# A change to a kernel

A Trainium2 kernel in Tile. Each change is traced through the code before it is run; then its result is given, and at the end why.

## The inputs

From the reference program:

~~~python
D_MODEL = 1024
BATCH = 1
SEQ = 512
DEPTH = 1
N_META = 16
BLOCK_Q = 128
RMS_EPS = 1e-6
MLA_HEADS = 16
MLA_Q_RANK = 256
MLA_KV_RANK = 128
MLA_NOPE_DIM = 64
MLA_ROPE_DIM = 32
MLA_V_DIM = 64
MLA_WIDTH = MLA_HEADS * MLA_V_DIM
MLA_SCALE = 1.0 / math.sqrt(MLA_NOPE_DIM + MLA_ROPE_DIM)
ROPE_THETA = 10000.0
FOX_HEADS = 16
FOX_HEAD_DIM = 64
FOX_WIDTH = FOX_HEADS * FOX_HEAD_DIM
FOX_SCALE = 1.0 / math.sqrt(FOX_HEAD_DIM)
IN_SPLITS = (MLA_Q_RANK, MLA_KV_RANK, MLA_ROPE_DIM, MLA_WIDTH,
             FOX_WIDTH, FOX_WIDTH, FOX_WIDTH, FOX_HEADS, FOX_WIDTH,
             D_MODEL, D_MODEL)
IN_WIDTH = sum(IN_SPLITS)
kernel_name = 'hybrid_mla_fox_gated_merge'
_drawn_inputs = setup_inputs
def setup_inputs(seed: int = 0) -> dict:
    key = jax.random.key(seed)
    ks = jax.random.split(key, 13)
    f32 = jnp.float32
    def gain(k, n):
        return 1.0 + 0.1 * jax.random.normal(k, (DEPTH, n), f32)
    def dense(k, fan_in, fan_out):
        return jax.random.normal(k, (DEPTH, fan_in, fan_out), f32) * fan_in ** -0.5
    return {
        'x': jax.random.normal(ks[0], (BATCH, SEQ, D_MODEL), f32),
        'meta_tokens': jax.random.normal(ks[1], (N_META, D_MODEL), f32),
        'pre_norm_g': gain(ks[2], D_MODEL),
        'w_in': dense(ks[3], D_MODEL, IN_WIDTH),
        'fox_forget_b': jax.random.uniform(ks[4], (DEPTH, FOX_HEADS), f32, 1.0, 4.0),
        'mla_q_norm_g': gain(ks[5], MLA_Q_RANK),
        'mla_kv_norm_g': gain(ks[6], MLA_KV_RANK),
        'w_uq': dense(ks[7], MLA_Q_RANK, MLA_HEADS * (MLA_NOPE_DIM + MLA_ROPE_DIM)),
        'w_ukv': dense(ks[8], MLA_KV_RANK, MLA_HEADS * (MLA_NOPE_DIM + MLA_V_DIM)),
        'w_br_mla': dense(ks[9], MLA_WIDTH, D_MODEL),
        'w_br_fox': dense(ks[10], FOX_WIDTH, D_MODEL),
        'w_out': dense(ks[11], D_MODEL, D_MODEL),
        'post_norm_g': gain(ks[12], D_MODEL),
    }
def setup_inputs(seed=0):
    import zlib
    import numpy as np
    out = dict(_drawn_inputs(seed))
    spreads = {}
    factors = {}
    for name, (base, spread) in spreads.items():
        noise = np.random.default_rng([zlib.crc32(name.encode()), seed]).standard_normal(out[name].shape)
        drawn = base * np.exp(spread * noise) if base else spread * noise
        out[name] = __import__('jax').numpy.asarray(drawn.astype(out[name].dtype))
    for name, factor in factors.items():
        out[name] = (out[name] * factor).astype(out[name].dtype)
    return out
~~~

## The kernel

This version passes the check below. Parts that the changes do not touch are left out, as marked.

~~~python
import math
from contextlib import ExitStack, nullcontext
import numpy as np
import concourse.bass as bass
import concourse.tile as tile
from concourse import mybir
from concourse.masks import make_identity
from concourse._compat import with_exitstack
F32 = mybir.dt.float32
F32R = mybir.dt.float32r
F16 = mybir.dt.float16
BF16 = mybir.dt.bfloat16
# ... lines 13 to 18 left out
D = 1024
S = 512
META = 16
L = S + META
NH = 16
KD = D // 128
# ... lines 25 to 29 left out
HD = 64
THETA = 10000.0
O_CQ, O_ZM, O_FQ, O_FK, O_FV, O_F, O_ZF, O_GA, O_GB = 0, 416, 1440, 2464, 3488, 4512, 4528, 5552, 6576
NSM = R_Q + R_KV + ROPE + NH
SC_MLA = 1.0 / math.sqrt(NOPE + ROPE)
SC_FOX = 4.0 / math.sqrt(HD)
NEG = -1.0e30
PSCALE = 512.0
GRP = ((0, 1, 2), (3,))
SF_STEP = 272
# ... lines 40 to 46 stand in the diff
@with_exitstack
def block_kernel(ctx: ExitStack, tc: tile.TileContext, x, meta_tokens, pre_norm_g, w_in, fox_forget_b,
                 mla_q_norm_g, mla_kv_norm_g, w_uq, w_ukv, w_br_mla, w_br_fox, w_out, post_norm_g,
                 rope_tok, rope_pe, out):
    nc = tc.nc
    x2 = x[0]
    out2 = out[0]
    win = w_in[0].rearrange("(k p) f -> p k f", p=128)
    wout = w_out[0].rearrange("(k p) f -> p k f", p=128)
    wbr = [w_br_mla[0].rearrange("(k p) f -> p k f", p=128), w_br_fox[0].rearrange("(k p) f -> p k f", p=128)]
    wuq = w_uq[0].rearrange("(k p) f -> p k f", p=128)
    wukv = w_ukv[0]
    const = ctx.enter_context(tc.tile_pool(name="const", bufs=1))
    dram = ctx.enter_context(tc.tile_pool(name="dram", bufs=1, space=DRAM))
# ... lines 61 to 65 left out
    uTh, uTl = [const.tile([128, KD, L], F32R, tag=f"token{n}", name=n) for n in ("uTh", "uTl")]
    hTh, hTl = (const.tile([128, KD, ROW16 + L - META], F16, tag=f"token{n}", name=n)[:, :, ROW16 - META :] for n in ("hTh", "hTl"))
    spread = const.tile([128, 128], BF16, tag="spread", name="spread")
    nc.gpsimd.memset(spread, 2.0 ** -14)
    su = const.tile([128, 16], F32, tag="su", name="su")
    padp = ctx.enter_context(tc.tile_pool(name="padp", bufs=1, side="right"))
# ... lines 72 to 74 left out
    wp = ctx.enter_context(tc.tile_pool(name="wp", bufs=3))
# ... lines 76 to 78 left out
    behind, lead, exps, held, first, halved, lowered = [], [], [], [], [], {}, {}
# ... lines 80 to 86 left out
        nc.tensor.matmul(*a, **k)
    def tps(*a):
        nc.tensor.transpose(*a)
    def split_lo(eng, lo, src, hi):
        return eng.tensor_tensor(out=lo, in0=src, in1=f32(hi), op=ALU.subtract)
    loads, more = [0], [None]
    def wload(srcs, room=None):
        uid[0] += 1
        u = uid[0]
# ... lines 96 to 103 stand in the diff
        parts = []
        for src in srcs:
            dims = src.shape[1:]
            w = int(np.prod(dims))
            names = "abcd"[: len(dims)]
            pat = f"p ({' '.join(names)}) -> p {' '.join(names)}"
            rv = raw[:, n : n + w].rearrange(pat, **{c: d for c, d in zip(names, dims)})
            dma(rv, src)
# ... lines 112 to 124 stand in the diff
            split_lo(low[0], wl[:, :n], raw[:, :n], wh[:, :n])
        return [(wh[:, o : o + w], wl[:, o : o + w]) for o, w in parts]
    def wunit(srcs):
        return wsplit(wload(srcs))
    def weights(srcs, wrap, up=0):
        st = {}
        def load():
            if "l" not in st:
                st["l"] = wload(srcs())
        def get():
            load()
            return wrap(wsplit(st["l"], up))
        get.load = load
        return get
    scp = ctx.enter_context(tc.tile_pool(name="scp", bufs=6))
    scale_bank = [None]
    def scales(ws):
        st = {}
        def peak(j):
            raw = ws[j].load()[1]
            if "sc" not in st:
                st["sc"] = scp.tile([128, 16], F32, tag="sc", name=f"sc{ws[0].src and uid[0]}")
            mp = st["sc"][:, 0:2].bitcast(BF16)[:, j : j + 1]
            tc.keep_in_program_order(nc.vector.tensor_reduce(out=mp, in_=raw, op=ALU.max, axis=AX.X, apply_absolute_value=True))
        def run_():
# ... lines 150 to 152 left out
            for w in ws:
                w.peak()
            sc, n = st["sc"], len(ws)
            ps = scale_bank[0](f"scale{uid[0]}")[:, 0:n]
            mm(ps, spread, sc[:, 0:2].bitcast(BF16)[:, 0:n], start=True, stop=True)
            t, inv, r = (sc[:, o : o + n] for o in (3, 7, 11))
            with tc.high_priority(offset=200):
# ... lines 160 to 162 left out
                nc.gpsimd.tensor_scalar(out=r, in0=t, scalar1=su[:, 5:6], scalar2=1.0, op0=ALU.mult, op1=ALU.mult)
            for j, w in enumerate(ws):
                w.s, w.r = inv[:, j : j + 1], r[:, j : j + 1]
        for j, w in enumerate(ws):
            w.scale, w.at = run_, j
            w.lift = lambda j=j: peak(j)
    class Halved:
        def __init__(self, src, room=None):
            self.src, self.room, self.ld, self.seen, self.scale, self.made = src, room, None, False, None, None
        def load(self):
            if self.ld is None:
                self.ld = wload([self.src()], self.room)
            return self.ld
        def peak(self):
            if not self.seen:
                self.seen = True
                self.lift()
        def __call__(self):
            if self.made is not None:
                return self.made
            if self.scale is None:
# ... lines 184 to 190 stand in the diff
            with tc.issue_after(held[0]) if held else nullcontext():
# ... lines 192 to 200 stand in the diff
        h, l = (t.rearrange("p (k f) -> p k f", k=nk) for t in part)
        return (lambda k: h[:, k, :]), (lambda k: l[:, k, :])
    def passes(ps, wh, wl, ah, al, nk, sl):
        n = 0
        for k in range(nk):
            for w, a in ((wh, ah), (wh, al), (wl, ah)):
                mm(ps, w(k), a(k)[:, sl], start=(n == 0), stop=(n == 3 * nk - 1))
                n += 1
    thp = ctx.enter_context(tc.tile_pool(name="thp", bufs=5, side="right"))
    cctx = ExitStack()
    cqk = cctx.enter_context(tc.tile_pool(name="cqk", bufs=1))
    cTh, cTl = (cqk.tile([128, 3, ROW + L - META], F32R, tag=n, name=n)[:, :, ROW - META :] for n in ("cTh", "cTl"))
    accp = ctx.enter_context(tc.tile_pool(name="accp", bufs=3, space=PSUM))
# ... lines 214 to 216 left out
    def unit(name, getw, act, nk, sls, done, banks=None):
# ... lines 218 to 223 left out
        for i, sl in enumerate(sls):
            n = sl.stop - sl.start
            for k in range(nk):
                def fn(i=i, sl=sl, k=k, n=n):
                    if "b" not in st:
                        st["b"] = prep()
                        for load in getattr(out[0][1], "nxt", ()):
                            load()
# ... lines 232 to 234 left out
                    (wh, wl), (ah, al) = st["w"], act(k)
                    for q, (w, a) in enumerate(((wh, ah), (wh, al), (wl, ah))):
# ... lines 237 to 241 left out
        if hasattr(getw, "load"):
            out[0][1].load = getw.load
# ... lines 244 to 255 left out
    def win_w(off, i, room=None):
        return Halved(lambda: win[:, :, off + 128 * i : off + 128 * i + 128], room)
    def run(steps):
        for _, fn in steps:
            fn()
    fctx = ExitStack()
    hlp = fctx.enter_context(tc.tile_pool(name="hlp", bufs=2))
    fx = fctx.enter_context(tc.tile_pool(name="fx", bufs=1))
# ... lines 264 to 266 left out
    def hl_done(key, n, w, getw=None):
        def done(i, ps):
# ... lines 269 to 273 left out
            with tc.high_priority(offset=30), tc.issue_after(normed[0]) if key == ("q", 0, 0) else nullcontext():
                hi, lo = hl[:, 0, o : o + w_], hl[:, 1, o : o + w_]
                halved[key, i] = (nc.scalar.activation(hi, ps, AF.Copy, scale=getw.r) if getw else nc.scalar.copy(hi, ps)).ins
            with tc.high_priority(offset=30):
                lowered[key, i] = (nc.vector.scalar_tensor_tensor(out=lo, in0=ps, scalar=getw.r, in1=f32(hi), op0=ALU.mult,
                                                                  op1=ALU.subtract) if getw else split_lo(nc.vector, lo, ps, hi)).ins
        return done
    def q_fox(pr):
        w = win_w(O_FQ, pr)
        return unit(f"fq{pr}", w, u_act, KD, REAL, hl_done(("q", 1, pr), S, S, w))
    def k_fox(pr):
        w = win_w(O_FK, pr)
        return unit(f"fk{pr}", w, u_act, KD, ALLT, hl_done(("k", 1, pr), L, HALF, w), keybank[0])
    lctx = ExitStack()
    with ExitStack() as ph:
        pa = ph.enter_context(tc.tile_pool(name="pa", bufs=2))
        pa1 = ph.enter_context(tc.tile_pool(name="pa1", bufs=1))
        pal = lctx.enter_context(tc.tile_pool(name="pal", bufs=1, side="right"))
        ppt = ph.enter_context(tc.tile_pool(name="ppt", bufs=2, space=PSUM))
        pps = ph.enter_context(tc.tile_pool(name="pps", bufs=2, space=PSUM, side="right"))
# ... lines 294 to 297 left out
        def load_h(t):
            pool, tag = (wp, "wraw") if t < 3 else (pa, "ht")
# ... lines 300 to 303 left out
            elif t < 4:
# ... lines 305 to 308 left out
        g8 = pa1.tile([KD, 128], F32, tag="g8", name="g8")
        nc.sync.dma_start(g8, pre_norm_g[0].rearrange("(k p) -> k p", p=128))
        gcol = pa1.tile([128, KD], F32, tag="gcol", name="gcol")
        load_h(1)
        wsh = pa1.tile([128, KD, NSM], F32R, tag="wsh", name="wsh")
        wsl = pa1.tile([128, KD, NSM], F32R, tag="wsl", name="wsl")
        wsr = []
        nsm0 = NSM - NH
        for c in range(4):
            r = pa.tile([128, 2, NSM], F32, tag="wsr", name=f"wsr{c}", bufs=4)
# ... lines 319 to 323 left out
        def small_lo(c, eng):
            cs = slice(2 * c, 2 * c + 2)
            return eng.tensor_tensor(out=wsl[:, cs, :], in0=wsr[c], in1=f32(wsh[:, cs, :]), op=ALU.subtract)
# ... lines 327 to 338 left out
        def rstd(dst, ss, n, epsc, rows, pin=lambda ins: ins):
            pin(nc.scalar.activation(dst, ss, AF.Sqrt, bias=eps_t[:rows, epsc : epsc + 1], scale=1.0 / n))
            pin(nc.vector.reciprocal(dst, dst))
        nc.vector.tensor_reduce(out=su[0:KD, 8:9].bitcast(BF16)[:, 0:1], in_=g8, op=ALU.max, axis=AX.X, apply_absolute_value=True)
        hns, sts, pts0, squared = {}, {}, {}, {}
        def squares(t, pin):
            rows = 128 if t < 4 else META
            ht = hts[t]
            hn = hns[t] = pa.tile([128, D], F32, tag="hn", name=f"hn{t}", bufs=3)
            st1 = sts[t] = pa.tile([128, 16], F32, tag="st1", name=f"st1_{t}")
            if t == 0:
                for i, sl in enumerate(halves):
                    pin(nc.scalar.activation(hn[:, sl], ht[:, sl], AF.Square, accum_out=st1[:, 2 + i : 3 + i]))
                pin(nc.vector.tensor_scalar(out=st1[:, 0:1], in0=st1[:, 2:3], scalar1=1.0 / D, scalar2=EPS, op0=ALU.mult,
                                            op1=ALU.add))
                pin(nc.scalar.activation(st1[:, 1:2], st1[:, 3:4], AF.Sqrt, bias=st1[:, 0:1], scale=1.0 / D))
# ... lines 355 to 358 left out
        def scaled(t, pin):
            rows = 128 if t < 4 else META
            for sl in halves if t == 0 else [slice(0, D)]:
                pin(nc.vector.tensor_scalar(out=hns[t][:rows, sl], in0=hts[t][:rows, sl], scalar1=sts[t][:rows, 1:2],
                                            scalar2=None, op0=ALU.mult))
# ... lines 364 to 372 left out
        def turned(t, lo, ks, pin):
            rows, d0 = (128, META + 128 * t) if t < 4 else (META, 0)
            for k in ks:
                src = pts0[t, k // 4][:, k % 4, :rows]
                hi, gk = (uTh if t < 2 else hTh)[:, k, d0 : d0 + rows], gcol[:, k : k + 1]
                if lo:
                    pin(nc.vector.scalar_tensor_tensor(out=uTl[:, k, d0 : d0 + rows], in0=src, scalar=gk, in1=f32(hi) if t < 2 else hi,
                                                       op0=ALU.mult, op1=ALU.subtract))
                else:
                    pin(nc.scalar.activation(hi, src, AF.Copy, scale=gk))
        def turned_all(t):
            rows, d0 = (128, META + 128 * t) if t < 4 else (META, 0)
            for half in range(2):
                um = pa.tile([128, 4, 16], F32, tag="um", name=f"um{t}_{half}")
                ks, ts = slice(4 * half, 4 * half + 4), slice(d0, d0 + rows)
                nc.vector.tensor_tensor(out=um, in0=pts0[t, half][:, :, :rows], op=ALU.mult,
# ... lines 389 to 392 left out
                nc.gpsimd.tensor_tensor(out=hTl[:, ks, ts], in0=um, in1=hTh[:, ks, ts], op=ALU.subtract)
        def widened(t, half, lo):
            ks, ts = slice(4 * half, 4 * half + 4), slice(META + 128 * t, META + 128 * t + 128)
            if lo:
# ... lines 397 to 399 left out
        def narrowed(t):
            ts = slice(META + 128 * t, META + 128 * t + 128)
            rest = pa.tile([128, D], F32, tag="hn", name=f"rest{t}", bufs=3).rearrange("p (k s) -> p k s", k=KD)
            nc.gpsimd.tensor_copy(hTh[:, :, ts], f32(uTh[:, :, ts]))
            nc.gpsimd.tensor_tensor(out=rest, in0=f32(uTh[:, :, ts]), in1=hTh[:, :, ts], op=ALU.subtract)
            nc.gpsimd.tensor_tensor(out=hTl[:, :, ts], in0=rest, in1=f32(uTl[:, :, ts]), op=ALU.add)
        psms = {}
        def small(t, which, ks=range(KD)):
# ... lines 408 to 412 left out
            for k in ks:
                for q, (u, w) in enumerate(((uTh, wsh), (uTl, wsh), (uTh, wsl))):
                    if q in which:
                        mm(psms[t][:rows, q0:NSM], u[:, k, ts], w[:, k, q0:], start=(k == 0 and q == 0),
                           stop=(k == KD - 1 and q == 2))
        def back(t):
# ... lines 419 to 424 left out
            for a, b, i in both:
                squared[t] = nc.scalar.activation(sm[:rows, a:b], psm[:rows, a:b], AF.Square, scale=su[:rows, 3 + i : 4 + i],
                                                  accum_out=st2[:rows, i : i + 1]).ins
            tm = [pa.tile([128, 2, 16], F32, tag="tm", name=f"tm{t}"), psm[:, NSM : NSM + 32].rearrange("p (c f) -> p c f", c=2)]
            for i in range(2):
                for cs in range(2):
                    nc.vector.tensor_tensor(out=tm[i][:rows, cs], in0=psm[:rows, k0 + 16 * i : k0 + 16 * i + 16],
                                            in1=rt[:rows, t, 2 * i + cs], op=ALU.mult)
# ... lines 433 to 435 left out
            nc.scalar.activation(sm[:rows, k0 + 32 :], psm[:rows, k0 + 32 : NSM], AF.Copy, scale=su[:rows, 1:2])
            for a, b, i in both:
                nc.vector.scalar_tensor_tensor(out=sm[:rows, a:b], in0=psm[:rows, a:b], scalar=st2[:rows, 2 + i : 3 + i],
                                               in1=gq[:rows, a:b], op0=ALU.mult, op1=ALU.mult)
            return sm
        def latent(t, sm):
            rows, d0, q0 = (128, META + 128 * t, 0) if t < 4 else (META, 0, R_Q)
            k0 = R_Q + R_KV
            pc = pps.tile([128, 4, 128], F32, tag="pc", name=f"pc{t}", bufs=1)
# ... lines 445 to 456 left out
        ph.enter_context(order)
# ... lines 458 to 463 left out
        tps(gps[:, 0, 0:KD], g8, ident[0:KD, 0:KD])
        squares(0, pin)
        scaled(0, pin)
        mm(gps[:, 1, 0:1], spread[0:KD], su[0:KD, 8:9].bitcast(BF16)[:, 0:1], start=True, stop=True)
        pin(nc.vector.tensor_single_scalar(out=su[:, 0:1].bitcast(I32), in_=gps[:, 1, 0:1].bitcast(I32), scalar=0x7F800000,
                                           op=ALU.bitwise_and))
        pin(nc.vector.tensor_scalar(out=su[:, 1:2], in0=su[:, 0:1], scalar1=2.0 ** -100, scalar2=32.0, op0=ALU.max, op1=ALU.mult))
        pin(nc.vector.reciprocal(su[:, 2:3], su[:, 1:2]))
        pin(nc.vector.tensor_scalar(out=gcol, in0=gps[:, 0, 0:KD], scalar1=su[:, 2:3], scalar2=None, op0=ALU.mult))
        for c, f in ((3, R_Q ** -0.5), (4, R_KV ** -0.5), (5, 0.5)):
            nc.gpsimd.tensor_scalar(out=su[:, c : c + 1], in0=su[:, 1:2], scalar1=f, scalar2=None, op0=ALU.mult)
# ... lines 475 to 481 left out
        turned(0, 0, range(KD), pin)
        small(0, (0,), range(2))
        turn(1)
        turned(0, 1, range(KD), pin)
        pin(small_lo(0, nc.gpsimd))
        turned(1, 0, range(KD), pin)
        turned(1, 1, range(KD), pin)
# ... lines 489 to 492 left out
        small(0, (0, 1), range(6, KD))
        small(1, (0, 1), range(6, KD))
        for c in (1, 2, 3):
            pin(small_lo(c, nc.vector))
        nc.gpsimd.tensor_scalar(out=rt, in0=rt, scalar1=su[:, 1:2], scalar2=1.0, op0=ALU.mult, op1=ALU.mult)
        nc.gpsimd.tensor_scalar(out=gq, in0=gq, scalar1=su[:, 1:2], scalar2=1.0, op0=ALU.mult, op1=ALU.mult)
# ... lines 499 to 510 left out
        turned(2, 0, range(KD), free)
        for half in range(2):
            widened(2, half, 0)
        turned(2, 1, range(KD), free)
# ... lines 515 to 517 left out
        three, first_half, second_half = (0, 1, 2), range(KD // 2), range(KD // 2, KD)
# ... lines 519 to 536 left out
        fq_.scale()
# ... lines 538 to 549 left out
        run(qk[:7])
        latent(3, sms[3])
        nc.scalar.activation(fa[:, 0], fT, AF.Abs)
        nc.scalar.activation(fa[:, 0], fa[:, 0], AF.Exp, scale=-1.0)
        nc.scalar.activation(fa[:, 0], fa[:, 0], AF.Ln, bias=1.0)
        nc.gpsimd.tensor_scalar(out=fa[:, 1], in0=fT, scalar1=-1.0 / SC_FOX, scalar2=0.0, op0=ALU.mult, op1=ALU.max)
        nc.vector.scalar_tensor_tensor(out=fa[:, 1], in0=fa[:, 0], scalar=1.0 / SC_FOX, in1=fa[:, 1], op0=ALU.mult, op1=ALU.add)
        early = [win_w(O_FV, 0), win_w(O_GB, 0)]
        scales(early)
        for w in early:
            w.load()
        run(qk[7:13])
        for w in early:
            w.peak()
        early[0].scale()
        early[0]()
        run(qk[13:])
# ... lines 567 to 577 left out
    def gate_unit(room=None, w=None):
        i, br = gates.pop(0)
        w = w or win_w((O_GA, O_GB)[br], i, room)
        def done(_, ps):
            if len(ths) % 7 > 4:
                ths[i, br] = thx[0].tile([128, S], F32, tag="thx", name=f"th{i}{br}")
            else:
                ths[i, br] = thp.tile([128, L], F32, tag="th", name=f"th{i}{br}")[:, 0:S]
            nc.scalar.activation(ths[i, br], ps, AF.Tanh, scale=w.r)
        return unit(f"pg{i}{br}", w, u_act, KD, REAL, done)
    with ExitStack() as att:
# ... lines 589 to 595 stand in the diff
            return lambda name: stp.tile([128, 512], F32, tag=tag, name=name)
        def ov_bank(name):
            return ovp.tile([128, 512], F32, tag="ov", name=name)
        def two(tag):
            return lambda name: bank(tag + name[-1])(name)
        keybank[0] = lambda name: bank("b0")(name) if name[-1] == "0" else acc(name)
        cb = [[thp.tile([128, L], F32, tag="th", name=f"cb{n}{h}") for h in range(2)] for n in "pm"]
        QP = ac.tile([128, S], F32R, tag="QP", name="QP")
        maskt = ac.tile([128, L + 16], BF16, tag="maskt", name="maskt")
        nc.gpsimd.memset(maskt, 0.0)
        nc.gpsimd.affine_select(out=maskt[:, 400:L], in_=maskt[:, 400:L], pattern=[[-1, 128]], base=0,
                                channel_multiplier=1, compare_op=ALU.is_ge, fill=NEG)
# ... lines 608 to 616 left out
        masks, normed, whole = [], [], []
        wuqh = wuq.rearrange("p k (h e) -> p k h e", e=NOPE + ROPE)
        def load_qp(pr):
            dma(f32(QP), qpe_dram[2 * pr : 2 * pr + 2].rearrange("h i x f s -> (h i x f) s"))
        def q_mla(pr):
            ld = []
            def load():
                if not ld:
                    ld.append(wload([wuq[:, :, 192 * pr : 192 * pr + 192], wukv[:, 256 * pr : 256 * pr + 256]]))
# ... lines 626 to 632 stand in the diff
                    with tc.issue_after(behind[0]) if behind else nullcontext():
                        nc.scalar.copy(to(wh), src)
                for src, to in cuts:
                    split_lo(nc.gpsimd, to(wl), src, to(wh))
                w = mw[pr] = [(wh[:, o : o + 128], wl[:, o : o + 128]) for o in range(0, 512, 128)]
                return (lambda k: w[k][0]), (lambda k: w[k][1])
            get.load = load
            halves = hl_done(("q", 0, pr), S, S)
            def q_done(i, ps):
# ... lines 642 to 645 left out
        def pe_unit(g):
            def room():
# ... lines 648 to 651 left out
            def results(x):
                if g == 0:
                    return gT[x][:, 4:6]
                return room()[x][:, 2:4]
            if g == 0:
                nc.sync.dma_start(room()[0][:, 0:2], rope_pe)
            out = []
            w = {}
            def half(xi, ws=None):
                if ws:
                    w[0] = ws
                return (lambda k: w[0][2 * xi + k][0]), (lambda k: w[0][2 * xi + k][1])
            def srcs():
                if g:
                    tc.keep_in_program_order(nc.sync.dma_start(room()[0][:, 0:2], rope_pe))
                return [wuqh[:, k, 8 * g : 8 * g + 8, NOPE + 16 * x : NOPE + 16 * x + 16]
                        for x in range(2) for k in range(2)]
            for xi in range(2):
                get = (lambda: half(1)) if xi else weights(srcs, lambda ws: half(0, ws))
                def done(i, ps, xi=xi):
                    r0, tt = room()
                    for cs in range(2):
                        nc.vector.tensor_tensor(out=tt[:, 2 * xi + cs], in0=ps, in1=r0[:, cs], op=ALU.mult)
                out += unit(f"ppe{g}{xi}", get, cq_act, 2, REAL, done)
            def rest(x):
                tt, rr = room()[1], results(x)
                with nullcontext() if g else tc.issue_after(masks[0]):
                    nc.gpsimd.tensor_tensor(out=tt[:, x], in0=tt[:, x], in1=tt[:, 3 - x], op=(ALU.subtract, ALU.add)[x])
                hi, lo = rr[:, 0], rr[:, 1]
                nc.gpsimd.tensor_copy(hi.bitcast(F32R), tt[:, x])
                split_lo(nc.gpsimd, lo.bitcast(F32R), tt[:, x], hi)
# ... lines 683 to 697 left out
        def v_unit(br, pr):
# ... lines 699 to 702 left out
            else:
                get, nk, act = early[0] if not pr else win_w(O_FV, pr), KD, u_act
            def done(i, ps):
                if i == 0:
                    st["sc"] = aw.tile([128, 16], F32, tag="vsc", name=f"vsc{br}{pr}", bufs=4)
# ... lines 708 to 715 left out
                nc.vector.tensor_scalar(out=sc[:, 2:3], in0=sc[:, 2:3], scalar1=2.0 ** -100, scalar2=2.0 ** -14,
                                        op0=ALU.max, op1=ALU.mult)
                nc.vector.reciprocal(sc[:, 3:4], sc[:, 2:3])
                if br:
                    nc.gpsimd.tensor_scalar(out=sc[:, 4:5], in0=sc[:, 2:3], scalar1=get.r, scalar2=2.0 / PSCALE, op0=ALU.mult,
                                            op1=ALU.mult)
                else:
                    nc.gpsimd.tensor_scalar(out=sc[:, 4:5], in0=sc[:, 2:3], scalar1=1.0 / PSCALE, scalar2=None, op0=ALU.mult)
                lead = st["ps"][:, 0:META]
                nc.scalar.activation(vh[:, 0, 0:64].rearrange("p (r c) -> p r c", c=32)[:, :, 0:META],
                                     lead.unsqueeze(1).broadcast_to([128, 2, META]), AF.Copy, scale=sc[:, 3:4])
                parts = [(vh[:, 0, 64 : 64 + META], lead, vh[:, 0, 0:META])]
                for q, p in enumerate((st["ps"][:, META:], ps)):
                    p = p.rearrange("p (j c) -> p j c", c=128)
                    hi, lo = (vh[:, 4 * q + 1 : 4 * q + 5].rearrange("p (j l) c -> p j l c", l=2)[:, :, l] for l in range(2))
                    nc.scalar.activation(hi, p, AF.Copy, scale=sc[:, 3:4])
                    parts.append((lo, p, hi))
                for lo, p, hi in parts:
                    nc.vector.scalar_tensor_tensor(out=lo, in0=p, scalar=sc[:, 3:4], in1=hi, op0=ALU.mult, op1=ALU.subtract)
# ... lines 735 to 739 left out
        def z_unit(br, pr):
            w = win_w((O_ZM, O_ZF)[br], pr)
            def done(i, pz):
                sil = aw.tile([128, S], F32, tag="sil", name=f"sil{br}{pr}")
                with tc.high_priority(offset=60), nullcontext() if pr or not br else tc.issue_after(normed[0]):
                    ins = nc.scalar.activation(sil, pz, AF.Tanh, scale=w.r)
                    nc.vector.scalar_tensor_tensor(out=sil, in0=sil, scalar=1.0, in1=pz, op0=ALU.add, op1=ALU.mult)
# ... lines 747 to 750 left out
                nc.gpsimd.tensor_scalar(out=sc[:, 5:6], in0=w.r, scalar1=sc[:, 4:5], scalar2=1.0, op0=ALU.mult, op1=ALU.mult)
            room = ov_bank if br and not pr else None
            return unit(f"z{br}{pr}", w, u_act, KD, REAL, done, room)
        def attention(br, pr):
            scale = (SC_MLA, SC_FOX)[br]
            three_first = (br, pr) == stages[0]
            nm_ = f"{br}{pr}"
            q, k = hls["q", br, pr], hls["k", br, pr]
            def sets(h, b, c0, w):
# ... lines 760 to 777 left out
            def evict(places):
                for b, c0, w, o, ps in places:
                    for h in range(2):
                        nb = sums["nb"][:, h, b : b + 1]
                        for a, e, in1 in added(h, b, c0, c0 + w):
                            with tc.high_priority(offset=100):
                                ins = nc.vector.tensor_tensor_reduce(
                                    out=sf_of(h, b)[:, a:e], in0=ps[h][:, o + a - c0 : o + e - c0],
                                    in1=in1, scale=-scale, scalar=3.0e38 if a == 0 else nb,
                                    op0=ALU.add, op1=ALU.min, accum_out=nb)
                return ins.ins
            def scores():
                for t in ("nb", "su", "ri"):
                    sums[t] = aw.tile([128, 2, 4], F32, tag=t, name=f"{t}{nm_}")
                for g in range(2):
                    sfs[g] = aw.tile([128, 2, (2 * SF_STEP + 400, L)[g]], F32, tag=f"sf{g}", name=f"sf{nm_}{g}", bufs=1)
                for rooms, parts in (([acc, acc], ((1, 0, 272, 0), (3, 0, CUT, 272))),
                                     ([bank("b0"), bank("b1")], ((0, 0, 144, 0), (3, CUT, L - CUT, 144))),
                                     ([bank("c0"), bank("c1")], ((2, 0, 400, 0),))):
                    ps = [room(f"st{nm_}{parts[0][0]}{h}") for h, room in enumerate(rooms)]
                    own = []
                    for b, c0, w, o in parts:
                        own.append((b, c0, w, o, ps))
                        for i, ops in enumerate(zip(*(sets(h, b, c0, w) for h in range(2)))):
# ... lines 802 to 806 left out
                        evict(own)
                if three_first:
                    whole[:] = [evict([p_ for p_ in places if p_[0] < 3])]
                exponentials((1, 0, 2) if three_first else (1, 0, 2, 3))
            def exponentials(bs):
                with tc.high_priority(offset=60):
                    for b in bs:
                        for h in range(2):
                            sf = sf_of(h, b)
# ... lines 816 to 822 stand in the diff
                    b0, nb_ = GRP[g][0], len(GRP[g])
                    su, ri = (sums[t][:, :, b0 : b0 + nb_] for t in ("su", "ri"))
                    if not (three_first and g):
                        inv = inverse(su, ri)
                    if three_first and g == 0:
                        with tc.issue_after(inv):
                            evict([p_ for p_ in places if p_[0] == 3])
                    mt = aw.tile([128, 2, nb_, META], F32, tag=f"mt{g}", name=f"mt{nm_}{g}", bufs=1)
                    src = sfs[g][:, :, 0 : SF_STEP * nb_].rearrange("p h (b c) -> p h b c", b=nb_)[:, :, :, 0:META]
                    dst = pn[g][:, 0 : PN_STEP * nb_].rearrange("p (b t) h c -> p h b t c", b=nb_)[:, :, :, 0]
                    nc.gpsimd.tensor_tensor(out=mt, in0=src, in1=ri.unsqueeze(3).broadcast_to([128, 2, nb_, META]),
                                            op=ALU.mult)
                    hi, lo, hi2 = (dst[:, :, :, 32 * i : 32 * i + META] for i in range(3))
                    nc.gpsimd.tensor_copy(hi, mt)
                    lead[:] = [nc.gpsimd.tensor_tensor(out=lo, in0=mt, in1=hi, op=ALU.subtract).ins]
                    nc.gpsimd.tensor_copy(hi2, mt)
                    def parts(b, h):
                        sf = sf_of(h, b)[:, META:].rearrange("p (j c) -> p j c", c=128)
                        t0 = PN_STEP * (b % 3) + 1
                        hi, lo = (pn[g][:, t0 : t0 + 2 * b + 2, h].rearrange("p (j l) c -> p j l c", l=2)[:, :, i]
                                  for i in range(2))
                        return sf, hi, lo, sums["ri"][:, h, b : b + 1]
                    def high(b, h):
                        sf, hi, _, rib = parts(b, h)
                        normed[:] = [nc.scalar.activation(hi, sf, AF.Copy, scale=rib).ins]
                    def lower(b, h):
                        sf, hi, lo, rib = parts(b, h)
                        nc.vector.scalar_tensor_tensor(out=lo, in0=sf, scalar=rib, in1=hi, op0=ALU.mult, op1=ALU.subtract)
                    early = three_first and g == 0
                    for b in GRP[g]:
                        if early and b == GRP[g][-1]:
# ... lines 854 to 857 left out
                            inv = inverse(*(sums[t][:, :, 3:4] for t in ("su", "ri")))
# ... lines 859 to 870 left out
            def values():
# ... lines 872 to 880 left out
                nc.vector.scalar_tensor_tensor(out=gT[br][:, pr, :], in0=po, scalar=vsc[br, pr][:, 5:6], in1=sils[br, pr],
                                               op0=ALU.mult, op1=ALU.mult)
# ... lines 883 to 891 left out
        def masked_bias():
            for h in range(2):
                plain, masked = cb[0][h], cb[1][h]
                with tc.issue_after(lead[0]) if lead else nullcontext():
                    nc.gpsimd.tensor_copy(masked[:, 0:META], plain[:, 0:META])
                    masks[:] = [nc.gpsimd.affine_select(out=masked[:, META:].rearrange("p (b c) -> p b c", c=128),
                                            in_=plain[:, META:].rearrange("p (b c) -> p b c", c=128),
                                            pattern=[[0, 4], [-1, 128]], base=0, channel_multiplier=1,
                                            compare_op=ALU.is_ge, fill=NEG).ins]
        def in_order():
            written[0] = True
        stages = [(br, pr) for pr in range(NH // 2) for br in (1, 0)]
        vts = {}
        def feed(br, pr):
            q = (q_mla, q_fox)[br](pr)
            k = (k_mla, k_fox)[br](pr)
            v, vts[br, pr] = v_unit(br, pr)
            return q, k, v
        def ahead(steps):
            fns = [fn for _, fn in steps if hasattr(fn, "load")]
            for n, fn in enumerate(fns):
                fn.nxt = [f.load for f in fns[n + 1 : n + 4] if not hasattr(f, "halved")]
        v, vts[1, 0] = v_unit(1, 0)
# ... lines 915 to 918 left out
        begun = g[4:]
        zs = {pr: (z_unit(1, pr), z_unit(0, pr)) for pr in range(NH // 2)}
        feeds = {n: feed(*stages[n]) for n in range(1, len(stages))}
        last_gates = [gate_unit() for _ in range(3)]
        tail = gate_unit()
        after = [gate_unit() for _ in range(2)]
        def halves_of(units):
            ws = [u[0][1].halved for u in units]
            scales(ws)
            return ws
        sets = [halves_of(((tail, *after) if n + 1 == len(stages) else zs[pr + 1]) if not br else feeds[n + 2] if n + 2 < len(stages) else last_gates)
                for n, (br, pr) in enumerate(stages)]
        first_z = halves_of(zs[0])
        def call(*fns):
            return [(0, fn) for fn in fns]
        def loads_of(ws):
            return call(*[w.load for w in ws])
        fills, middles = [], []
        for si, (br, pr) in enumerate(stages):
            last = si + 1 == len(stages)
            ws = sets[si]
# ... lines 940 to 955 stand in the diff
            fills.append(fill)
        ahead(opening + sum(fills, []) + tail)
        for w in first_z:
            w.load()
        run(pe0)
        sums_out[:] = bias(0)
        behind.clear()
        for r in (64, 32, 96):
            nc.sync.dma_start(f32(KP[0][r : r + ROPE]), f32(KP[0][0:ROPE]))
# ... lines 965 to 967 left out
        gT += [const.tile([128, KD, S], F32, tag=f"tokenuT{n}", name=f"gT{i}") for i, n in enumerate("hl")]
        for w in first_z:
            w.peak()
        run(opening[len(pe0) : -4])
        first_z[0].scale()
        first_z[0]()
        for w in sets[0]:
            w.load()
        behind[:] = [halved[("k", 1, 0), 1]]
        run(opening[-4:])
        behind.clear()
        late = []
        for si, (br, pr) in enumerate(stages):
            last = si + 1 == len(stages)
            sc, n0, n1, va = attention(br, pr)
            fill = fills[si]
# ... lines 984 to 986 left out
            if si == 0:
                run(fill[:5])
                run(vts[1, 0] + pe_rest)
                n0()
                bias(1)
                low[0] = nc.vector
                for ahead_ in [fn.prep for _, fn in fill[5:] if hasattr(fn, "prep")][:2]:
                    first[:] = [60]
                    with tc.issue_after(whole[0]):
                        ahead_()
                    first.clear()
                low[0] = nc.gpsimd
# ... lines 999 to 1005 stand in the diff
                run(fill[:3])
                if si == 3:
                    stores(4, 8)
                run(fill[3:5])
                if si == 1:
                    behind[:] = exps[:1]
                if si == 2:
                    behind.clear()
# ... lines 1014 to 1019 stand in the diff
                run(fill[9:11])
                if br:
                    behind[:] = [halved[("k", 1, pr), 1]]
                run(fill[11:12])
# ... lines 1024 to 1030 stand in the diff
                if 6 <= si < 8:
                    written[0] = True
                    rest1(si - 6)
                    written[0] = False
                run(fill[12:])
            written[0] = False
            if si == 1:
                behind[:] = [halved[("k", 1, 1), 0]]
            late = [va]
        run(tail[:4])
        after[1][0][1].halved()
        va()
        run(tail[4:])
    more[0] = None
    fctx.close()
    cctx.close()
    low[0] = nc.vector
    with ExitStack() as mg:
        mg.enter_context(tc.manual_schedule(engines={mybir.EngineType.PE}))
        m1 = mg.enter_context(tc.tile_pool(name="m1", bufs=1, side="right"))
        mgg = ExitStack()
        m2 = mgg.enter_context(tc.tile_pool(name="m2", bufs=1))
        HK = KD // 2
        gh, gl = (m2.tile([128, KD, S], F32R, tag=n, name=n) for n in ("gh", "gl"))
        thx[0] = mgg.enter_context(tc.tile_pool(name="thx", bufs=2))
        sp = mgg.enter_context(tc.tile_pool(name="sp", bufs=5, space=PSUM))
        tb = [m1.tile([128, HK, 512], F32, tag=f"tb{n}", name=f"tb{n}") for n in range(4)]
# ... lines 1058 to 1061 left out
        def spare_room(n, dt):
            return m1.tile([128, 1024], dt, tag=f"room{n}", name=f"room{n}_{uid[0]}")
# ... lines 1064 to 1068 left out
        def halved_g(br):
            for k in range(KD):
                nc.scalar.copy(gh[:, k], gT[br][:, k])
                split_lo(nc.vector, gl[:, k], gT[br][:, k], gh[:, k])
        def py(i, br):
            def get():
                return by_k(wunit([wbr[br][:, :, 128 * i : 128 * i + 128]])[0], KD)
            def done(_, ps):
                nc.vector.scalar_tensor_tensor(out=gT[br][:, i], in0=ths[i, br], scalar=1.0, in1=ps, op0=ALU.add, op1=ALU.mult)
            run(unit(f"py{i}{br}", get, lambda k: (gh[:, k, :], gl[:, k, :]), KD, [slice(0, S)], done))
# ... lines 1079 to 1084 left out
        def tsum(n, half):
# ... lines 1086 to 1088 left out
            nc.vector.tensor_tensor(out=out, in0=a, in1=b, op=ALU.subtract)
        def ssum(ks):
            kt = slice(ks.start + HK, ks.stop + HK)
            m11, m21, m12, m22 = mx[:, ks, 0:256], mx[:, ks, 256:512], mx[:, kt, 0:256], mx[:, kt, 256:512]
            for o, p, q, op in ((m22, m21, m22, ALU.add), (m21, m11, m21, ALU.subtract), (m11, m22, m11, ALU.subtract),
                                (m12, m12, m11, ALU.subtract)):
# ... lines 1095 to 1098 left out
        lo_, up = slice(0, 256), slice(256, 512)
        kb = [slice(0, HK), slice(HK, KD)]
# ... lines 1101 to 1103 left out
        A11, A12, A22, S1 = ([t[:, kb[q], ts] for t in (gh, gl)] for q, ts in ((0, lo_), (1, lo_), (1, up), (0, up)))
        S2, S3, S4 = a1, [t[:, :, lo_] for t in a2], [t[:, :, up] for t in a2]
        g11, g21, g12, g22 = (gT[1][:, kb[q], ts] for q, ts in ((0, lo_), (0, up), (1, lo_), (1, up)))
        def comb(out, p, q, op=ALU.subtract):
            nc.vector.tensor_tensor(out=out, in0=p, in1=q, op=op)
        def pair_py(i, br):
            j, g, wb = i + HK, gT[br], wbr[br]
            ra, rb = (wload([wb[:, :, 128 * f : 128 * f + 128]])[1] for f in (i, j))
# ... lines 1112 to 1114 left out
            c11, c21, c12, c22 = g[:, i, lo_], g[:, i, up], g[:, j, lo_], g[:, j, up]
            th1, th2 = ths[i, br], ths[j, br]
            room = []
            def take(src):
                if not room:
                    uid[0] += 1
                    hl = room_of(uid[0], UP)
                    room.extend([[t[:, sl] for t in hl] for sl in (slice(0, 512), slice(512, 1024))])
                to = room.pop(0)
                split_to(to, src)
                return to
            def prod(ps, a, w, first, last):
                q = 0
                for k in range(HK):
                    for wx, ax in ((w[0], a[0]), (w[0], a[1]), (w[1], a[0])):
                        mm(ps, wx[:, 128 * k : 128 * k + 128], ax[:, k], start=(first and q == 0), stop=(last and q == 11),
                           skip_group_check=True)
                        q += 1
            def gated(dst, th, ts, ps, add):
                if add:
                    held[:] = [nc.vector.tensor_tensor(out=dst, in0=ps, in1=dst, op=ALU.add).ins]
                return nc.vector.scalar_tensor_tensor(out=dst, in0=th[:, ts], scalar=1.0, in1=dst if add else ps, op0=ALU.add, op1=ALU.mult)
# ... lines 1137 to 1158 left out
            gated(c22, th2, up, X, True)
# ... lines 1160 to 1164 left out
            closed[i] = gated(c21, th1, up, X, False).ins
# ... lines 1166 to 1172 left out
        run(after[0])
# ... lines 1174 to 1179 left out
        run(after[1])
# ... lines 1181 to 1192 left out
        for i in range(HK):
            for w in lws[2 * i : 2 * i + 2]:
                w.peak()
            for at in pairs[i]:
                if at:
                    lws[2 * i].scale()
            for half in range(2):
                run(later[2 * i + half])
# ... lines 1201 to 1211 left out
        for n, i in enumerate(PAIRED):
            if not n:
                lws[-1].scale()
            py(i, 0)
            if not n:
                run(later[-1])
                sum_rooms()
            elif n >= 4:
# ... lines 1220 to 1225 left out
        o1 = mg.enter_context(tc.tile_pool(name="o1", bufs=1))
        op5 = mg.enter_context(tc.tile_pool(name="op5", bufs=5, space=PSUM))
# ... lines 1228 to 1238 left out
        def summed(n, c):
            uid[0] += 1
            raw = tb[n][:, 2 * c : 2 * c + 2].rearrange("p k f -> p (k f)")
            return by_k(wsplit((uid[0], raw, [(0, 1024)], 1024))[0], 2)
        def put_in(n, c, to):
            raw = tb[n][:, 2 * c : 2 * c + 2]
            hi, lo = (t.rearrange("p k s -> p (k s)").rearrange("p (k f) -> p k f", k=2) for t in to)
            nc.scalar.copy(hi, raw)
            split_lo(nc.vector, lo, raw, hi)
            return (lambda k: hi[:, k]), (lambda k: lo[:, k])
        pin = tc.keep_in_program_order
        def block(ps, a, t0, w, c, r, first, last, cs=slice(0, 512)):
            q = 0
            for kk in range(2):
                k = 2 * c + kk
                ts = slice(t0 + 128 * r, t0 + 128 * r + 128)
                for x, b in ((a[0], w[0]), (a[1], w[0]), (a[0], w[1])):
                    mm(ps[r][:, cs], x[:, k, ts], b(kk)[:, cs], start=(first and c == 0 and q == 0), stop=(last and c == 1 and q == 5),
                       skip_group_check=True)
                    q += 1
        def product(ps, a, t0, getw, first, last):
            for c in range(2):
                w = getw(c)
                for r in range(2):
                    block(ps, a, t0, w, c, r, first, last)
        def squares_of(src, t, n, w=512):
            nc.scalar.activation(jk[:, :w], src, AF.Square, accum_out=ss[:, t, n : n + 1])
        def first_sum(t, n):
            pin(nc.vector.tensor_scalar(out=ss[:, t, 2:3], in0=ss[:, t, n : n + 1], scalar1=1.0 / D, scalar2=4.0 * EPS,
                                        op0=ALU.mult, op1=ALU.add))
        def scaled_g(t, sl, src=None):
            pin(nc.vector.tensor_tensor(out=yo[:, t, sl], in0=yo[:, t, sl] if src is None else src, in1=gp[:, sl], op=ALU.mult))
        def finish_t(t, n, order):
            nc.scalar.activation(ss[:, t, 3:4], ss[:, t, n : n + 1], AF.Sqrt, bias=ss[:, t, 2:3], scale=1.0 / D)
            pin(nc.vector.reciprocal(ss[:, t, 3:4], ss[:, t, 3:4]))
            for sl_ in order:
                pin(nc.vector.scalar_tensor_tensor(out=yo[:, t, sl_], in0=yo[:, t, sl_], scalar=ss[:, t, 3:4],
                                                   in1=xr[:, t, sl_], op0=ALU.mult, op1=ALU.add))
# ... lines 1277 to 1356 left out
~~~

## The check

Each version is built for the chip and then run in the instruction-level simulator with its race detector on. The run must end, and the outputs must be finite and agree with the reference within bounds. A version can fail by a data race, a semaphore race, a deadlock, NaN or inf, wrong values, a read of memory that it has not written, or a refusal by the build. The simulator fills memory that was never written with NaN and refuses most reads of bytes that still belong to an earlier tile. Tile gives a tile its slot at its first write; tiles of one tag take their slots in the order in which the code first writes them, while other ready work may be reordered; a deadlock over slots is found when the kernel is built.

## Change 1, to the kernel above

~~~diff
--- before.py
+++ after.py
@@ -40,7 +40,7 @@
 PN_STEP = 5
 HALF = 272
 CUT = 240
-ROW = 64
+ROW = 16
 ROW16 = 32
 def f32(ap):
     return ap.bitcast(F32)
@@ -96,8 +96,10 @@
         loads[0] += 1
         if room is not None:
             raw = room()
-        elif more[0] is not None and loads[0] % 5 > 2:
+        elif more[0] is not None and loads[0] % 8 > 4:
             raw = more[0].tile([128, 1024], F32, tag="wraw2", name=f"wraw{u}")
+        elif loads[0] % (8 if more[0] is not None else 5) < 2:
+            raw = f32(wp.tile([128, 1088], F32R, tag="wb", name=f"wraw{u}", bufs=2)[:, 0:1024])
         else:
             raw = wp.tile([128, 1024], F32, tag="wraw", name=f"wraw{u}")
         n = 0
@@ -112,13 +114,20 @@
             parts.append((n, w))
             n += w
         return u, raw, parts, n
-    low = [nc.gpsimd]
+    low, rooms = [nc.gpsimd], [0]
     def room_of(u, up=0):
-        w = wp.tile([128, 2112], F32R, tag="w", name=f"w{u}")
-        return [w[:, o + up : o + up + 1024] for o in (0, 1024)]
+        rooms[0] += 1
+        tag, n = ("wb", 2) if rooms[0] % 3 == 0 else ("w", 4)
+        return [wp.tile([128, 1088], F32R, tag=tag, name=f"{a}{u}", bufs=n)[:, up : up + 1024] for a in ("w", "wl")]
+    def half_rooms(u):
+        w = wp.tile([128, 1088], F32R, tag="w", name=f"w{u}", bufs=4)
+        return w[:, 0:512], w[:, 512:1024]
     def wsplit(ld, up=0):
         u, raw, parts, n = ld
-        wh, wl = room_of(u, up)
+        if n > 512:
+            wh, wl = room_of(u, up)
+        else:
+            wh, wl = half_rooms(u)
         with tc.issue_after(behind[0]) if behind else nullcontext(), tc.high_priority(offset=first[0]) if first else nullcontext():
             nc.scalar.copy(wh[:, :n], raw[:, :n])
         with tc.issue_after(held[0]) if held else nullcontext():
@@ -184,7 +193,7 @@
                 scales([self])
             self.scale()
             u, raw, parts, n = self.ld
-            room = wp.tile([128, 2112], F32R, tag="w", name=f"w{u}")
+            room = wp.tile([128, 1088], F32R, tag="w", name=f"w{u}", bufs=4)
             hi, lo = (room.bitcast(F16)[:, o : o + 1024] for o in (0, 1024))
             with tc.issue_after(behind[0]) if behind else nullcontext(), tc.high_priority(offset=first[0]) if first else nullcontext():
                 nc.scalar.activation(hi, raw, AF.Copy, scale=self.s)
@@ -192,9 +201,8 @@
                 if low[0] is nc.vector:
                     nc.vector.scalar_tensor_tensor(out=lo, in0=raw, scalar=self.s, in1=hi, op0=ALU.mult, op1=ALU.subtract)
                 else:
-                    whole_ = f32(room[:, 1024:2048])
-                    nc.gpsimd.tensor_scalar(out=whole_, in0=raw, scalar1=self.s, scalar2=1.0, op0=ALU.mult, op1=ALU.mult)
-                    nc.gpsimd.tensor_tensor(out=lo, in0=whole_, in1=hi, op=ALU.subtract)
+                    nc.gpsimd.tensor_scalar(out=raw, in0=raw, scalar1=self.s, scalar2=1.0, op0=ALU.mult, op1=ALU.mult)
+                    nc.gpsimd.tensor_tensor(out=lo, in0=raw, in1=hi, op=ALU.subtract)
             self.made = by_k((hi, lo), KD)
             return self.made
     def by_k(part, nk):
@@ -589,7 +597,7 @@
         att.enter_context(tc.manual_schedule(engines={mybir.EngineType.PE}))
         ac = att.enter_context(tc.tile_pool(name="ac", bufs=1))
         aw = att.enter_context(tc.tile_pool(name="aw", bufs=2))
-        more[0] = att.enter_context(tc.tile_pool(name="wx", bufs=2))
+        more[0] = att.enter_context(tc.tile_pool(name="wx", bufs=3))
         stp = att.enter_context(tc.tile_pool(name="stp", bufs=1, space=PSUM))
         ovp = att.enter_context(tc.tile_pool(name="ovp", bufs=1, space=PSUM))
         def bank(tag):
@@ -626,7 +634,7 @@
             def get():
                 load()
                 u, raw, _, _ = ld[0]
-                wh, wl = room_of(u)
+                wh, wl = half_rooms(u)
                 cuts = [(raw[:, 0:384].rearrange("p (b e) -> p b e", e=96)[:, :, 0:NOPE], lambda t: t[:, 0:256].rearrange("p (b e) -> p b e", e=NOPE)),
                         (raw[:, 384:640].rearrange("p (h a e) -> p a h e", h=2, a=2), lambda t: t[:, 256:512].rearrange("p (a h e) -> p a h e", a=2, h=2))]
                 for src, to in cuts:
@@ -816,7 +824,7 @@
                             exps[b // 3] = nc.scalar.activation(sf, sf, AF.Exp, bias=sums["nb"][:, h, b : b + 1],
                                                                 scale=-1.0, accum_out=sums["su"][:, h, b : b + 1]).ins
             def inverse(su, ri):
-                nc.vector.tensor_scalar(out=su, in0=su, scalar1=1.0 / PSCALE, scalar2=None, op0=ALU.mult)
+                nc.vector.scalar_tensor_tensor(out=su, in0=su, scalar=1.0 / PSCALE, in1=su, op0=ALU.mult, op1=ALU.min)
                 return nc.vector.reciprocal(ri, su).ins
             def norm(g):
                 def fn():
@@ -940,16 +948,17 @@
             if br == 1:
                 za, zb = zs[pr]
                 q, k, v = feeds[si + 1]
-                fill = (vts[br, pr] if pr else begun) + za + q + zb[:3] + k + zb[3:5] + v + call(ws[0].scale, ws[0]) + zb[5:] + call(ws[1])
-                fill += loads_of(sets[si + 1])
+                fill = (vts[br, pr] if pr else begun) + za + q + zb[:3] + k + zb[3:5] + v + call(ws[0]) + zb[5:] + call(ws[1])
                 middles.append([])
             else:
                 q, k, v = last_gates if last else feeds[si + 1]
                 if last:
-                    fill = vts[br, pr] + q + k[:4] + call(ws[0].scale, ws[0]) + k[4:] + v + call(ws[1])
+                    fill = vts[br, pr] + q + k[:4] + call(ws[0]) + k[4:] + v + call(ws[1])
                 else:
-                    fill = vts[br, pr] + q + k[:KD] + v[:4] + call(ws[0].scale, ws[0]) + v[4:] + k[KD:] + call(ws[1]) + loads_of(sets[si + 1])
+                    fill = vts[br, pr] + q + k[:KD] + v[:4] + call(ws[0]) + v[4:] + k[KD:] + call(ws[1])
                 middles.append([sets[si - 1][2]])
+            if si + 2 < len(stages):
+                fill += loads_of(sets[si + 2])
             if si == 5:
                 pe, rest1, _ = pe_unit(1)
                 fill[20:20] = pe
@@ -999,7 +1008,13 @@
                 n1()
                 for w in sets[0]:
                     w.peak()
-                run(fill[5:])
+                run(fill[5:9])
+                for w in sets[1]:
+                    w.load()
+                run(fill[9:-5])
+                for w in sets[1]:
+                    w.peak()
+                run(fill[-5:])
             else:
                 if si == 1:
                     stores(2, 4)
@@ -1014,6 +1029,7 @@
                 n0()
                 if pr and not (br or last):
                     bias(pr + 1)
+                sets[si][0].scale()
                 for job in middles[si]:
                     job()
                 run(fill[5:9])
@@ -1024,7 +1040,7 @@
                 if br:
                     behind.clear()
                 n1()
-                for w in sets[si]:
+                for w in sets[si + 1] if not last else ():
                     w.peak()
                 if not (br or last):
                     masked_bias()
~~~

### Trace

**Step 1. The hunks, in order.**
- Constants: `ROW` 64 to 16, which resizes `cTh`/`cTl` in `cqk`.
- `wload`: `wraw2` is chosen on `loads[0] % 8 > 4`. A new arm puts raws in tag `wb` of `wp` (2 slots of 1088 F32R, 4352 bytes). `wraw` takes the rest.
- `room_of`: was one `w` tile of 2112; now two tiles of 1088, both from `w` (4 slots) or, every third call, both from `wb` (2 slots). `half_rooms` is new, and `wsplit` picks by `n > 512`.
- `Halved.__call__`: room of 1088, and the gpsimd path scales `raw` in place.
- `wx` gets 3 slots. `q_mla` uses `half_rooms`.
- `inverse`: one `scalar_tensor_tensor` with a min.
- Fills: scale calls removed, loads moved to set `si + 2`; stage 0 loads and peaks `sets[1]`; `sets[si][0].scale()` added; peaks moved to `sets[si + 1]`.

**Step 2. `ROW`.** Does the slice stay inside the tile? `[128, 3, ROW + L - META]` is 16 + 528 - 16 = 528 columns, and `ROW - META` is 0, so the view is 0 to 528, width L. Other uses of `ROW`, if any, are in left-out lines.

**Step 3. Sizes of the rooms.** The old tile of 2112 with `o + up + 1024` at o = 1024 allowed `up` to 64; the new 1088 allows `up + 1024` with the same 64. Halved views 1088 F32R as 2176 F16 and uses 0 to 2048. `half_rooms` uses 0 to 512 and 512 to 1024; q_mla's two cuts fill 256 + 256 = 512. All inside.

**Step 4. Scaling in place.** Can `hi` read the scaled raw, or a peak be spoiled? `nc.scalar.activation(hi, raw, AF.Copy, scale=self.s)` is written before `nc.gpsimd.tensor_scalar(out=raw, in0=raw, ...)`, so Tile orders the write after that read. The reduce in `peak` comes earlier still, because `run_` calls `w.peak()` for every member. `self.made` stops a second pass. Then `lo` is raw·s - hi, as before. Both operands are SBUF, legal for GpSimd.

**Step 5. `inverse`.** out = min(su/512, su). `su` is a sum of exponentials, so it is positive and the minimum is su/512. The values are unchanged, and the operands are same-shape SBUF views.

**Step 6. Scales and peaks.** Is any factor read before it exists?
- `__call__` itself runs `self.scale()`, so stage 0, which lacks the new line, still gets its scale in `call(ws[0])`.
- The existing `early[0].scale()` followed by `early[0]()` calls it twice; the guard would be in left-out lines 150 to 152.
- `sets[1]` is loaded and peaked inside stage 0. `sets[2]` is loaded at the end of fill 0 and peaked in stage 1. In the last stage, `if not last else ()` avoids an index past the end.

Nothing is peaked before its load.

**Step 7. Raw slots in the attention phase.** Indices 0, 1 go to `wb`, 2 to 4 to `wraw`, 5 to 7 to `wraw2`: eight slots, each reused about eight loads later if the raws are released in the order of their loads. A pair of stages makes three fox loads, two z loads and one MLA load, about six in all. The third fox load for `si + 2` therefore reuses roughly the slot of the previous first one, which `call(ws[0])` has already split. The z loads follow the third fox weight, consumed by `middles`. No cycle shows here. Visible splits here use `half_rooms` (640 columns in q_mla, 512 in `pe_unit`) or Halved's own `w` tile; `v_unit`'s lines 699 to 702 are left out.

**Step 8. `wb` holding raw and room together.** After attention `more[0] = None`, so raws go to `wb` when `loads[0] % 5 < 2`. There the 1024-column weights run:
`return by_k(wunit([wbr[br][:, :, 128 * i : 128 * i + 128]])[0], KD)`.
`n` is 8 × 128 = 1024, so `wsplit` calls `room_of`. If `rooms[0] % 3 == 0`, both `wh` and `wl` are `wb`. What happens when the raw is also in `wb`?
- The raw holds slot 0 from its DMA.
- `nc.scalar.copy(wh[:, :n], raw[:, :n])` first-writes `wh`: slot 1.
- `split_lo(low[0], wl[:, :n], raw[:, :n], wh[:, :n])` first-writes `wl` and needs a third slot. Slot 0 is freed only after the raw's last reader, which is this same instruction; slot 1 only after all readers of `wh`, and this same instruction is one of them (`in1=f32(hi)`).

This is a closed cycle. Two slots cannot serve three live tiles.

**Step 9. Do the residues meet?** `PAIRED` has more than four entries (`elif n >= 4`), and each `py(i, 0)` makes one load and one room. Nothing printed between the first five calls makes another load, though `sum_rooms` and lines 1220 to 1225 are not printed. Taking the two counters as advancing together over n = 0 to 4, loads cover all five residues:
- rooms hit at n = 0 and 3, or 1 and 4: load residues x and x + 3. Both avoid 0 and 1 only for x = 4 (4, 2). x = 2 gives 0, x = 3 gives 1.
- rooms hit only at n = 2: safe for x = 2, 3, 4.

Over all fifteen alignments, five are safe for these calls. If there are eight calls, three hits (x, x + 3, x + 1) are never safe; two hits (n = 2, 5) are safe only for x = 4. The starting counts depend on left-out lines, so the exact n is not formed.

**Step 10. `pair_py`.** `ra, rb = (wload(...)[1] for f in (i, j))` takes two loads in a row, and `take` calls `room_of(uid[0], UP)` for every two 512-column pieces. If the split pieces still depend on `ra` or `rb` while one sits in `wb`, and a third room asks for both `wb` slots, the same cycle forms. The sources of `take` are in lines 1137 to 1158, unseen, so this only adds exposure: if the pairs run four times at two raws each, it would be hard to keep every raw out of residues 0 and 1.

**Step 11. Space.** `w` goes from 3 × 8448 = 25344 bytes to 4 × 4352 = 17408, and `wb` adds 8704: +768. `wx` adds 4096, and `cTh`/`cTl` give back 2 × 3 × 48 × 4 = 1152. Net about +3.7 KB during attention; the total cannot be formed.

**Step 12. Weighing.** The arithmetic, the scale order and the raw rotation in attention hold. The shared two-slot tag has no room for a raw together with its own two split halves, and the consecutive `py` loads make that meeting likely on most alignments. The expected failure is a slot deadlock found by the build. The remaining doubt is the counter phase, which left-out lines decide.

Verdict before the run: it deadlocks (chance of passing: 30 in 100).

### Result

The version deadlocked.

~~~text
DeadlockException: Deadlock detected!
Tile wl92_6669 (needed by I-6671, InstTensorTensor from kernel.py::91) is waiting for a slot of tag 'wb' of pool 'wp' (bufs=2); all of that tag's slots are held by w92_6668, wraw92_6666.
Tile wraw100_6991 (needed by I-6992, InstDMACopy from kernel.py::82) is waiting for a slot of tag 'wraw' of pool 'wp' (bufs=3); all of that tag's slots are held by wraw95_6771, wraw98_6900, wraw99_6973.
If the tiles on a line above must be live at the same time, raise bufs= for their tag or give some of them another tag.
  line 1369, in kernel: with _tile.TileContext(nc) as tc:
~~~

## Trying a fix

Step 8 found this: in `wsplit`, `wraw92` and `w92` hold both `wb` slots, and `wl92`, first written by the instruction that last reads `wraw92`, waits. `wraw100` likely waits behind it. Once `more[0]` is cleared, raws must leave `wb` to the rooms.

~~~diff
--- before.py
+++ after.py
@@ -90,5 +90,5 @@
     def split_lo(eng, lo, src, hi):
         return eng.tensor_tensor(out=lo, in0=src, in1=f32(hi), op=ALU.subtract)
-    loads, more = [0], [None]
+    loads, more, shared = [0], [None], [True]
     def wload(srcs, room=None):
         uid[0] += 1
@@ -99,5 +99,5 @@
         elif more[0] is not None and loads[0] % 8 > 4:
             raw = more[0].tile([128, 1024], F32, tag="wraw2", name=f"wraw{u}")
-        elif loads[0] % (8 if more[0] is not None else 5) < 2:
+        elif shared[0] and loads[0] % (8 if more[0] is not None else 5) < 2:
             raw = f32(wp.tile([128, 1088], F32R, tag="wb", name=f"wraw{u}", bufs=2)[:, 0:1024])
         else:
@@ -1059,4 +1059,5 @@
         run(tail[4:])
     more[0] = None
+    shared[0] = False
     fctx.close()
     cctx.close()
~~~

After attention new raws rotate over the three `wraw` slots, as before the change, and every third `room_of` pair owns both `wb` slots, so `wl92` gets its slot. No space is added. The risk is that `Halved` rooms and pairs compete for the four `w` slots in left-out lines, or that the first deadlock hid a later fault. Three consecutive pairs still fit, so a pass is more likely than not. Chance of passing: 72 in 100.

The patched version passed the check.

The run confirms that the patch cures the fault for the check; the patched version was not run on a chip. The try says that "raws must leave `wb`"; counted in slots alone, a third `wb` slot would also have served this split, but its 4352 bytes would have had to fit as well. Given up is the new raw rotation after attention: three `wraw` slots instead of five. Whether the four `w` slots are ever contended rests on left-out lines, and the pass shows no deadlock there.

## Why change 1 failed

The rule, from the code and the message: an instruction that reads both tiles holding a two-slot tag cannot first-write a third tile of it. Before the change, a raw that `wload` placed itself never shared a tag with its halves: it lay in `wraw` or `wraw2`, and both halves that `room_of` gave were views of one `w` tile, so such a split needed one slot.

On a chip. The build stops while the instructions are being ordered, so no program exists and nothing reaches a chip.

The trace in hindsight. The forecast was right, by the right cause. Step 8 decided it. The count in step 9 holds when x is read as the load residue at the first `rooms` hit: hits at n = 0, 3 and at n = 1, 4 leave one safe residue each, x = 4, and a single hit at n = 2 leaves three, x = 2, 3, 4, which makes five of fifteen. Steps 9 and 10 rested on left-out lines for the counter phase. The patched version kept the new rooms and the rotation during attention, and it passed.

To carry over. When a change lets a source tile share a tag with the tiles made from it, count for each phase's rotation the tiles one instruction needs live at once, and compare with the tag's `bufs`.
